# A change to a kernel

A Trainium2 kernel in Tile for eight cores. Each change is traced through the code before it is run; then its result is given, and at the end why.

## The inputs

From the reference program:

~~~python
D_MODEL = 2048
BATCH = 1
SEQ = 512
DEPTH = 1
D_MIX = D_MODEL
ATT_WIDTH = D_MIX // 2
ATT_HEADS = 16
ATT_HEAD_DIM = ATT_WIDTH // ATT_HEADS
DILATED_PATTERNS = ((128, 1), (512, 4), (2048, 16))
GLA_WIDTH = D_MIX - ATT_WIDTH
GLA_HEADS = 4
GLA_KEY_WIDTH = GLA_WIDTH // 2
GLA_DK = GLA_KEY_WIDTH // GLA_HEADS
GLA_DV = GLA_WIDTH // GLA_HEADS
GLA_GATE_RANK = 16
GLA_GATE_NORM = 16.0
GLA_CHUNK = 64
REL_BUCKETS = 32
REL_MAX_DIST = 1024
EPS = 1e-6
NEG_INF = -1e30
PROJ_SIZES = (ATT_WIDTH, ATT_WIDTH, ATT_WIDTH, ATT_WIDTH,
              GLA_KEY_WIDTH, GLA_KEY_WIDTH, GLA_WIDTH, GLA_WIDTH,
              GLA_GATE_RANK, GLA_GATE_RANK)
PROJ_COLS = int(sum(PROJ_SIZES))
PROJ_SPLITS = [int(s) for s in np.cumsum(PROJ_SIZES)[:-1]]
kernel_name = "hybrid_dilated_attn_gla_block"
_drawn_inputs = setup_float32
def setup_float32(seed: int = 0) -> dict:
    key = jax.random.key(0)
    ks = jax.random.split(key, 14)
    f32 = jnp.float32
    x = jax.random.normal(ks[0], (BATCH, SEQ, D_MODEL), f32)
    c = jax.random.normal(ks[1], (BATCH, D_MODEL), f32)
    w_cond = jax.random.normal(ks[2], (DEPTH, D_MODEL, 3 * D_MODEL), f32) * (0.5 * D_MODEL ** -0.5)
    b_cond = jax.random.normal(ks[3], (DEPTH, 3 * D_MODEL), f32) * 0.02
    w_in = jax.random.normal(ks[4], (DEPTH, D_MODEL, PROJ_COLS), f32) * (D_MODEL ** -0.5)
    gla_gate_up_fwd = jax.random.normal(ks[5], (DEPTH, GLA_GATE_RANK, GLA_KEY_WIDTH), f32) * (GLA_GATE_RANK ** -0.5)
    gla_gate_bias_fwd = jax.random.normal(ks[6], (DEPTH, GLA_KEY_WIDTH), f32) * 0.01
    gla_gate_up_bwd = jax.random.normal(ks[7], (DEPTH, GLA_GATE_RANK, GLA_KEY_WIDTH), f32) * (GLA_GATE_RANK ** -0.5)
    gla_gate_bias_bwd = jax.random.normal(ks[8], (DEPTH, GLA_KEY_WIDTH), f32) * 0.01
    gla_norm_gain = 1.0 + 0.02 * jax.random.normal(ks[9], (DEPTH, GLA_WIDTH), f32)
    rel_bias = jax.random.normal(ks[10], (REL_BUCKETS, ATT_HEADS), f32) * 0.5
    w_out = jax.random.normal(ks[11], (DEPTH, D_MIX, D_MODEL), f32) * (D_MIX ** -0.5)
    final_gain = 1.0 + 0.02 * jax.random.normal(ks[12], (D_MODEL,), f32)
    return {"x": x, "c": c, "w_cond": w_cond, "b_cond": b_cond, "w_in": w_in,
            "gla_gate_up_fwd": gla_gate_up_fwd, "gla_gate_bias_fwd": gla_gate_bias_fwd,
            "gla_gate_up_bwd": gla_gate_up_bwd, "gla_gate_bias_bwd": gla_gate_bias_bwd,
            "gla_norm_gain": gla_norm_gain, "rel_bias": rel_bias, "w_out": w_out,
            "final_gain": final_gain}
def setup_float32(seed=0):
    import zlib
    import numpy as np
    out = dict(_drawn_inputs(seed))
    spreads = {}
    factors = {'b_cond': 3.817,
     'gla_gate_up_fwd': 3.991,
     'gla_gate_bias_fwd': 49.709,
     'gla_gate_up_bwd': 3.325,
     'gla_gate_bias_bwd': 42.043,
     'gla_norm_gain': 29.018,
     'rel_bias': 5.499,
     'final_gain': 8.358}
    for name, (base, spread) in spreads.items():
        noise = np.random.default_rng([zlib.crc32(name.encode()), seed]).standard_normal(out[name].shape)
        drawn = base * np.exp(spread * noise) if base else spread * noise
        out[name] = __import__('jax').numpy.asarray(drawn.astype(out[name].dtype))
    for name, factor in factors.items():
        out[name] = (out[name] * factor).astype(out[name].dtype)
    return out
def setup_inputs():
    return {k: jnp.asarray(v).astype(jnp.bfloat16) for k, v in setup_float32(0).items()}
~~~

## The kernel

This version passes the check below.

~~~python
import numpy as np
import ml_dtypes
from concourse import mybir
import concourse.bass as bass
BF = mybir.dt.bfloat16
F32 = mybir.dt.float32
U16 = mybir.dt.uint16
ACT = mybir.ActivationFunctionType
ALU = mybir.AluOpType
GROUP = [list(range(8))]
EPS = 1e-6
def input_shard_spec():
    return {}
def _bucket(rel):
    n = np.abs(rel)
    large = 8 + (np.log(np.maximum(n, 1) / 8) / np.log(1024 / 8) * 8).astype(np.int32)
    large = np.minimum(large, 15)
    return np.where(rel > 0, 16, 0) + np.where(n < 8, n, large)
def _constants():
    delta = np.arange(1024) - 511
    bucket = _bucket(delta)
    onehot = np.zeros((32, 1024), np.float32)
    onehot[bucket, np.arange(1024)] = 1.0
    count = (np.abs(delta) <= 64).astype(np.int32)
    count += (delta % 4 == 0) & (np.abs(delta) <= 256)
    count += delta % 16 == 0
    logc = np.where(count > 0, np.log(np.maximum(count, 1)), -1e30).astype(np.float32)
    j = np.arange(128)[:, None]
    i = np.arange(128)[None, :]
    bf = ml_dtypes.bfloat16
    tri = np.stack([np.eye(128), np.eye(128)[::-1], j <= i, j >= i, (j - i) % 64 == 0], axis=1).astype(bf)
    return onehot.astype(bf), np.stack([logc, logc]), tri
def kernel(tc, ins, outs):
    nc = tc.nc
    onehot_d, logc_d, tri_d = [nc.inline_tensor(a, name=n) for a, n in zip(_constants(), ("onehot", "logc", "tri"))]
    fdram = nc.dram_tensor("fdram", [2, 2, 1024], BF)
    x = ins["x"][0]
    wc = ins["w_cond"][0].rearrange("(p j) n -> p j n", j=16)
    wi = ins["w_in"][0].rearrange("(k p) n -> p k n", p=128)
    wo_d = ins["w_out"][0].rearrange("(k p) n -> p k n", p=128)
    out = outs[0][0]
    pid = nc.sync.partition_id()
    pidg = nc.gpsimd.partition_id()
    pidv = nc.vector.partition_id()
    nc.scalar.preload_act_table_set("natural_log_exp_and_others")
    def after(a, b, kind=mybir.DependencyClass.Sync):
        tc.add_manual_dep(a.ins, b.ins.name, mybir.DependencyInfo(kind, mybir.DependencyReason.DATA), reason="pace")
    def order(a, b):
        after(a, b, mybir.DependencyClass.NoSync)
    with tc.sbuf_pool(name="sb", bufs=1) as sb, tc.psum_pool(name="ps", bufs=2) as ps:
        def T(shape, dt, name, bufs=1, tag=None):
            return sb.tile(shape, dt, name=name, bufs=bufs, tag=tag or name)
        def acc(shape, name):
            return ps.tile(shape, F32, name=name, tag="acc", bufs=4)
        def sps(shape, name):
            return ps.tile(shape, F32, name=name, tag="s", bufs=2)
        def trp(shape, name):
            return ps.tile(shape, BF, name=name, tag="tr", bufs=2)
        fl = T([2, 2, 1024], F32, "fl", tag="hT")
        xab = [T([128, 8, 4, 2, 64], BF, f"xab{i}", tag=f"xab{i}") for i in range(2)]
        mod = T([128, 8, 4], F32, "mod")
        ssg = T([128, 8, 4], F32, "ssg")
        aall = [T([128, 8, 128], BF, f"aall{b}") for b in range(4)]
        zall = [T([128, 8, 258], U16, f"zall{b}") for b in range(4)]
        x1 = T([128, 1024], BF, "x1")
        for h in range(2):
            nc.sync.dma_start(out=x1[h * 64:(h + 1) * 64, :], in_=x[bass.ds(pid * 64, 64), h * 1024:(h + 1) * 1024])
        tri = T([128, 5, 128], BF, "tri")
        nc.scalar.dma_start(out=tri[:], in_=tri_d[:, :, :])
        ident, flip = tri[:, 0, :], tri[:, 1, :]
        cT = T([128, 16], BF, "cT")
        nc.scalar.dma_start(out=cT[:], in_=ins["c"][0].rearrange("(p j) -> p j", j=16))
        wcs = T([128, 16, 512], BF, "wcs", tag="big")
        for h in range(4):
            js = slice(4 * h, 4 * h + 4)
            for lo, off in ((256, 0), (0, 2048)):
                nc.sync.dma_start(out=wcs[:, js, lo:lo + 256], in_=wc[:, js, bass.ds(pid * 256 + off, 256)])
        brow = T([1, 2, 256], BF, "brow")
        nc.gpsimd.dma_start(out=brow[:], in_=ins["b_cond"][0:1].rearrange("o (t n) -> o t n", t=3)[:, 0:2, bass.ds(pidg * 256, 256)])
        rel = T([32, 2], BF, "rel")
        nc.gpsimd.dma_start(out=rel[:], in_=ins["rel_bias"][:, bass.ds(pidg * 2, 2)])
        onehot = T([32, 1024], BF, "onehot")
        nc.gpsimd.dma_start(out=onehot[:], in_=onehot_d[:, :])
        logc = fl[:, 1]
        nc.gpsimd.dma_start(out=logc, in_=logc_d[:, :])
        up = T([33, 2, 128], BF, "up")
        nc.vector.memset(up[:], 0.0)
        ones = T([1, 1], BF, "ones")
        nc.vector.memset(ones[:], 1.0)
        zero4 = T([128, 4], BF, "zero4")
        nc.vector.memset(zero4[:], 0.0)
        epst = T([128, 1], F32, "epst")
        nc.vector.memset(epst[:], EPS)
        lns = T([128, 1], F32, "lns")
        nc.vector.memset(lns[:], float(np.log(128.0 ** -0.5)))
        nhalf = T([128, 4], F32, "nhalf")
        nc.vector.memset(nhalf[:], -0.5)
        lrT = T([33, 512], BF, "lrT")
        nc.vector.memset(lrT[32:33, :], 1.0)
        pair = T([128, 128], F32, "pair")
        nc.vector.tensor_copy(pair[:], tri[:, 4, :])
        ce = T([128, 16], F32, "ce")
        nc.scalar.activation(ce[:], cT[:], ACT.Exp, scale=-1.0)
        nc.vector.tensor_scalar_add(ce[:], ce[:], 1.0)
        nc.vector.reciprocal(ce[:], ce[:])
        sc = T([128, 16], BF, "sc")
        nc.vector.tensor_mul(sc[:], ce[:], cT[:])
        sq = T([128, 1024], BF, "sq")
        ssx = T([128, 1], F32, "ssx")
        rx = T([128, 1], F32, "rx")
        nc.scalar.activation(sq[:], x1[:], ACT.Square, accum_out=ssx[:])
        pss = sps([128, 1], "pss")
        nc.tensor.matmul(pss[:], pair[:], ssx[:], start=True, stop=True)
        nc.scalar.activation(rx[:], pss[:], ACT.Ln, bias=epst[:], scale=1.0 / 2048)
        nc.scalar.activation(rx[:], rx[:], ACT.Exp, scale=-0.5)
        xn = T([128, 1024], BF, "xn")
        nc.vector.tensor_scalar(xn[:], x1[:], rx[:], None, ALU.mult)
        xT1 = [T([128, 4, 128], BF, f"xT1{i}") for i in range(2)]
        for i in range(2):
            tp = trp([128, 4, 128], "tp")
            for j in range(4):
                itp = nc.tensor.transpose(tp[:, j, :], xn[:, (4 * i + j) * 128:(4 * i + j + 1) * 128], ident)
            if i == 0:
                nc.vector.tensor_copy(xT1[i][:], tp[:])
            else:
                nc.scalar.copy(xT1[i][:], tp[:])
        gqk = T([128, 8, 512], BF, "gqk")
        gall = T([128, 8, 512], BF, "gall")
        shared = [t[:] for t in (*xab, mod, gqk, ssg, gall, *aall, *zall)]
        with tc.collective(replica_groups=GROUP, shared_outs=shared, sems=14) as cc:
            sems = iter(cc.sems)
            def send(dst, srct):
                sem = next(sems)
                n = cc.remote_dma_broadcast_einops(dst, srct, remote_sem=sem, repeat="R p f -> S p R f")
                return lambda: cc.wait_inc(sem, n, acquire=[dst])
            rx0 = send(xab[0][:].rearrange("p r a b c -> p r (a b c)"), xT1[0][:].rearrange("p a b -> p (a b)"))
            pm = sps([128, 4], "pm")
            order(nc.tensor.matmul(pm[:], ident, zero4[:], start=True, stop=False, skip_group_check=True), itp)
            bro = [brow[:, 1, 0:128], brow[:, 1, 128:256], brow[:, 0, 0:128], brow[:, 0, 128:256]]
            for n in range(4):
                nc.tensor.matmul(pm[:, n:n + 1], bro[n], ones[:], start=False, stop=False, skip_group_check=True)
            for j in range(16):
                for n in range(4):
                    ipm = nc.tensor.matmul(pm[:, n:n + 1], wcs[:, j, n * 128:(n + 1) * 128], sc[:, j:j + 1],
                                     start=False, stop=(j == 15 and n == 3), skip_group_check=True)
            mod1 = T([128, 4], F32, "mod1")
            nc.vector.tensor_scalar_add(mod1[:, 0:2], pm[:, 0:2], 1.0)
            modi = nc.vector.tensor_copy(mod1[:, 2:4], pm[:, 2:4])
            rmod = send(mod[:], mod1[:])
            rx1 = send(xab[1][:].rearrange("p r a b c -> p r (a b c)"), xT1[1][:].rearrange("p a b -> p (a b)"))
            hcol = (pidg // 2) * 128
            nc.gpsimd.dma_start(out=up[0:16, 0, :], in_=ins["gla_gate_up_fwd"][0, :, bass.ds(hcol, 128)])
            nc.gpsimd.dma_start(out=up[16:32, 1, :], in_=ins["gla_gate_up_bwd"][0, :, bass.ds(hcol, 128)])
            nc.gpsimd.dma_start(out=up[32:33, 0, :], in_=ins["gla_gate_bias_fwd"][0:1, bass.ds(hcol, 128)])
            nc.gpsimd.dma_start(out=up[32:33, 1, :], in_=ins["gla_gate_bias_bwd"][0:1, bass.ds(hcol, 128)])
            rx0()
            rmod()
            rx1()
            def wload(name, off, gate=None):
                w = T([128, 16, 128], BF, name, tag="w", bufs=3)
                i = nc.sync.dma_start(out=w[:], in_=wi[:, :, bass.ds(off, 128)])
                if gate is not None:
                    after(i, gate)
                return w
            wT1 = T([128, 16, 160], BF, "wT1")
            for lo in (0, 4):
                for base in (lo, lo + 8):
                    ks = slice(base, base + 4)
                    i = nc.sync.dma_start(out=wT1[:, ks, 0:128], in_=wi[:, ks, bass.ds(pid * 128 + 5120, 128)])
                    after(i, modi)
                if lo == 0:
                    after(nc.sync.dma_start(out=wT1[:, :, 128:160], in_=wi[:, :, 7168:7200]), modi)
            wg1 = wload("wg1", (pid % 2) * 512 + (pid // 2) * 128 + 4096)
            waq = wload("waq", pid * 128)
            wak = wload("wak", pid * 128 + 1024)
            w2 = T([128, 2, 16, 128], BF, "w2", tag="xab1")
            wgg, wav = w2[:, 0], w2[:, 1]
            fsb = fl[:, 0]
            fh = T([2, 1024], BF, "fh", tag="D", bufs=2)
            flo = T([2, 1024], BF, "flo", tag="D", bufs=2)
            for hf in range(2):
                cols = slice(hf * 512, (hf + 1) * 512)
                pf = sps([2, 512], "pf")
                order(nc.tensor.matmul(pf[:], rel[:], onehot[:, cols], start=True, stop=True), ipm)
                order(nc.vector.tensor_add(fsb[:, cols], pf[:], logc[:, cols]), modi)
            nc.vector.tensor_copy(fh[:], fsb)
            nc.vector.tensor_tensor(flo[:], fsb, fh[:], ALU.subtract)
            nc.gpsimd.dma_start(out=fdram[:, 0, :], in_=fh[:])
            nc.gpsimd.dma_start(out=fdram[:, 1, :], in_=flo[:])
            KORDER = [k + 8 * h for k in range(8) for h in range(2)]
            hT = T([128, 16, 512], BF, "hT")
            for n, kt in enumerate(KORDER):
                src_ = xab[(kt % 8) // 4][:, :, kt % 4, kt // 8, :]
                dst = hT[:, kt, :].rearrange("p (r t) -> p r t", r=8)
                s1, s2 = mod[:, kt // 2, kt % 2:kt % 2 + 1], mod[:, kt // 2, 2 + kt % 2:3 + kt % 2]
                if n % 3 == 2:
                    nc.scalar.activation(dst, src_, ACT.Identity, bias=s2, scale=s1)
                else:
                    nc.vector.tensor_scalar(dst, src_, s1, s2, ALU.mult, ALU.add)
            wt = T([128, 512], BF, "wt")
            nc.vector.memset(wt[:], 0.0)
            wf = sps([128, 512], "wf")
            for n in range(10):
                order(nc.tensor.matmul(wf[:], wt[:, 0:128], wt[:], start=(n == 0), stop=(n == 9)), ipm)
            pT1 = [acc([128, 160], "pT1") for _ in range(4)]
            for n, kt in enumerate(KORDER):
                for b in range(4):
                    nc.tensor.matmul(pT1[b][:], hT[:, kt, b * 128:(b + 1) * 128], wT1[:, kt, :], start=(n == 0), stop=(n == 15))
            gv = T([128, 4, 128], BF, "gv")
            lr = T([128, 4, 32], BF, "lr")
            for b in range(4):
                nc.vector.tensor_copy(lr[:, b, :], pT1[b][:, 128:160])
                nc.scalar.copy(gv[:, b, :], pT1[b][:, 0:128])
            def colproj(w, p):
                for n, kt in enumerate(KORDER):
                    nc.tensor.matmul(p[:], w[:, kt, :], hT[:, kt, :], start=(n == 0), stop=(n == 15))
                return p
            pl = trp([32, 512], "pl")
            for b in range(4):
                nc.tensor.transpose(pl[:, b * 128:(b + 1) * 128], lr[:, b, :], ident)
            nc.vector.tensor_copy(lrT[0:32, :], pl[:])
            pzs = []
            for d in range(2):
                pz = acc([128, 512], "pz")
                nc.tensor.matmul(pz[:], up[:, d, :], lrT[:], start=True, stop=True)
                u = T([128, 512], F32, "u", bufs=2)
                nc.vector.tensor_scalar(u[:], pz[:], -1.0, 40.0, ALU.mult, ALU.min)
                nc.scalar.activation(u[:], u[:], ACT.Exp)
                nc.scalar.activation(u[:], u[:], ACT.Ln, bias=1.0)
                pzs.append((pz, u))
            fac = {}
            for d in range(2):
                pz, u = pzs[d]
                g = T([128, 512], F32, "g", bufs=2)
                nc.vector.scalar_tensor_tensor(g[:], pz[:], -1.0, u[:], ALU.mult, ALU.max)
                cs = T([128, 513], F32, f"cs{d}")
                nc.vector.memset(cs[:, 0:1], 0.0)
                nc.vector.tensor_tensor_scan(cs[:, 1:513], g[:], g[:], 0.0, ALU.add, ALU.bypass)
                C = cs[:, 1:513] if d == 0 else cs[:, 0:512]
                m = T([128, 4], F32, f"m{d}")
                nc.vector.tensor_copy(m[:], cs[:, 64:512:128])
                D = T([128, 4, 128], F32, "D", bufs=2)
                nc.vector.tensor_tensor(D[:], C.rearrange("p (c i) -> p c i", c=4), m[:].unsqueeze(2).to_broadcast([128, 4, 128]), ALU.subtract)
                sq_ = -1.0 / 16 if d == 0 else 1.0 / 16
                fq = T([128, 512], BF, f"fq{d}")
                fk = T([128, 512], BF, f"fk{d}")
                nc.scalar.activation(fk[:], D[:].rearrange("p c i -> p (c i)"), ACT.Exp, scale=-sq_)
                nc.scalar.activation(fq[:], D[:].rearrange("p c i -> p (c i)"), ACT.Exp, scale=sq_, bias=lns[:])
                dm = T([128, 3], F32, f"dm{d}")
                nc.vector.tensor_tensor(dm[:], m[:, 1:4], m[:, 0:3], ALU.subtract)
                f = T([128, 3], F32, f"f{d}")
                nc.scalar.activation(f[:], dm[:], ACT.Exp, scale=-1.0 / 16)
                fac[d] = (fq, fk, f)
            nc.sync.dma_start(out=wgg, in_=wi[:, :, bass.ds(pid * 128 + 6144, 128)])
            pg = colproj(wg1, sps([128, 512], "pg"))
            gqk1 = T([128, 512], BF, "gqk1")
            nc.scalar.copy(gqk1[:], pg[:])
            rgqk = send(gqk[:], gqk1[:])
            rgqk()
            Rall = T([128, 2, 2, 896], BF, "R", tag="xab0")
            nc.gpsimd.dma_start(out=Rall[:], in_=bass.AP(fdram, 0, [[1, 128], [1024, 4], [1, 896]]))
            pq = colproj(waq, acc([128, 512], "pq"))
            aq = T([128, 512], BF, "aq")
            iaq = nc.scalar.activation(aq[:], pq[:], ACT.Copy, scale=0.125)
            after(nc.sync.dma_start(out=wav, in_=wi[:, :, bass.ds(pid * 128 + 2048, 128)]), iaq)
            pk = colproj(wak, acc([128, 512], "pk"))
            ak = T([128, 512], BF, "ak")
            iak = nc.scalar.copy(ak[:], pk[:])
            wg = T([128, 16, 256], BF, "wg")
            after(nc.sync.dma_start(out=wg[:], in_=wc[:, :, bass.ds(pid * 256 + 4096, 256)]), iak)
            wo = T([128, 16, 256], BF, "wo")
            after(nc.sync.dma_start(out=wo[:], in_=wo_d[:, :, bass.ds(pid * 256, 256)]), iak)
            wag = wload("wag", pid * 128 + 3072, iak)
            bg = T([128, 256], BF, "bg")
            after(nc.sync.dma_start(out=bg[:], in_=ins["b_cond"][0:1, bass.ds(pid * 256 + 4096, 256)].to_broadcast([128, 256])), iak)
            gn = T([128, 128], BF, "gn")
            after(nc.sync.dma_start(out=gn[:], in_=ins["gla_norm_gain"][0:1, bass.ds(pid * 128, 128)].to_broadcast([128, 128])), iak)
            fg = T([128, 256], BF, "fg")
            after(nc.sync.dma_start(out=fg[:], in_=ins["final_gain"][bass.ds(pid * 256, 256)].unsqueeze(0).to_broadcast([128, 256])), iak)
            xs = T([128, 4, 256], BF, "xs")
            after(nc.sync.dma_start(out=xs[:], in_=x.rearrange("(b p) d -> p b d", p=128)[:, :, bass.ds(pid * 256, 256)]), iak)
            big2 = T([128, 8192], BF, "big2", tag="big")
            PTall = big2[:, 0:4096].rearrange("p (u k t) -> p u k t", u=8, k=4)
            Mall = big2[:, 4096:4096 + 3584].bitcast(F32).rearrange("p (h j) -> p h j", h=2)
            M = []
            for h in range(2):
                t = Mall[:, h]
                for hf in range(2):
                    cols = slice(hf * 448, (hf + 1) * 448)
                    pM = sps([128, 448], "pM")
                    nc.tensor.matmul(pM[:], flip, Rall[:, h, 0, cols], start=True, stop=False)
                    nc.tensor.matmul(pM[:], flip, Rall[:, h, 1, cols], start=False, stop=True)
                    nc.scalar.copy(t[:, cols], pM[:])
                M.append(t)
            PTs, rds = {}, {}
            def scores(b, h):
                hp = slice(h * 64, h * 64 + 64)
                s = sps([128, 512], "s")
                nc.tensor.matmul(s[:], aq[hp, b * 128:(b + 1) * 128], ak[hp, :], start=True, stop=True)
                sbt = T([128, 512], F32, "sbt", bufs=2)
                nm = T([128, 1], F32, "nm", bufs=4)
                i = nc.vector.tensor_tensor_reduce(sbt[:], s[:], M[h][:, 384 - 128 * b:896 - 128 * b], -1.0, 3e38, ALU.add, ALU.min, accum_out=nm[:])
                order(i, iqt[1])
                P = T([128, 512], BF, "P", bufs=2)
                den = T([128, 1], F32, "den", bufs=8)
                nc.scalar.activation(P[:], sbt[:], ACT.Exp, bias=nm[:], scale=-1.0, accum_out=den[:])
                ptp = trp([128, 512], "ptp")
                for k in range(4):
                    nc.tensor.transpose(ptp[:, k * 128:(k + 1) * 128], P[:, k * 128:(k + 1) * 128], ident)
                PT = PTall[:, 2 * b + h]
                if h == 0:
                    nc.vector.tensor_copy(PT.rearrange("p a b -> p (a b)"), ptp[:])
                else:
                    nc.scalar.copy(PT.rearrange("p a b -> p (a b)"), ptp[:])
                rd = T([128, 1], F32, "rd", bufs=8)
                nc.vector.reciprocal(rd[:], den[:])
                PTs[b, h], rds[b, h] = PT, rd
            p2 = pidv // 2 * 2
            o_ps = acc([128, 4, 128], "o_ps")
            qts, atts, Ss = {}, {}, {}
            iqt = []
            def gla_dir(d):
                fq, fk, f = fac[d]
                qt = T([128, 512], BF, f"qt{d}")
                kt_ = T([128, 512], BF, f"kt{d}")
                nc.vector.tensor_mul(kt_[:], gqk[:, bass.ds(p2 + 1, 1), :].rearrange("p a f -> p (a f)"), fk[:])
                iqt.append(nc.vector.tensor_mul(qt[:], gqk[:, bass.ds(p2, 1), :].rearrange("p a f -> p (a f)"), fq[:]))
                seq = [0, 1, 2] if d == 0 else [3, 2, 1]
                pt = trp([128, 4, 128], "pt")
                for c in seq:
                    nc.tensor.transpose(pt[:, c, :], kt_[:, c * 128:(c + 1) * 128], ident)
                kk = T([128, 4, 128], BF, f"kk{d}")
                lo = min(seq)
                nc.scalar.copy(kk[:, lo:lo + 3, :], pt[:, lo:lo + 3, :])
                pa = acc([128, 4, 128], "pa")
                for c in range(4):
                    cc_ = slice(c * 128, (c + 1) * 128)
                    nc.tensor.matmul(pa[:, c, :], kt_[:, cc_], qt[:, cc_], start=True, stop=True)
                att = T([128, 4, 128], BF, f"att{d}")
                nc.vector.scalar_tensor_tensor(att[:], pa[:], 3e38, tri[:, 2 + d:3 + d, :].to_broadcast([128, 4, 128]), ALU.min, ALU.mult)
                pkv = acc([128, 4, 128], "pkv")
                for c in seq:
                    nc.tensor.matmul(pkv[:, c, :], kk[:, c, :], gv[:, c, :], start=True, stop=True)
                S = T([128, 4, 128], BF, f"S{d}")
                U = None
                for n, c in enumerate(seq):
                    fi = c if d == 0 else c - 1
                    Un = T([128, 128], F32, "U", bufs=4)
                    if U is None:
                        nc.vector.tensor_copy(Un[:], pkv[:, c, :])
                    else:
                        fp = seq[n - 1] if d == 0 else seq[n - 1] - 1
                        nc.vector.scalar_tensor_tensor(Un[:], U[:], f[:, fp:fp + 1], pkv[:, c, :], ALU.mult, ALU.add)
                    U = Un
                    tgt = c + 1 if d == 0 else c - 1
                    nc.vector.tensor_scalar(S[:, tgt, :], U[:], f[:, fi:fi + 1], None, ALU.mult)
                qts[d], atts[d], Ss[d] = qt, att, S
            av = T([128, 4, 128], BF, "av")
            sag = T([128, 4, 128], F32, "sag")
            sgg = T([128, 4, 128], F32, "sgg")
            gb = T([128, 4, 128], F32, "gb")
            def tokproj(w, b):
                p = acc([128, 128], "pT2")
                for n, kt in enumerate(KORDER):
                    nc.tensor.matmul(p[:], hT[:, kt, b * 128:(b + 1) * 128], w[:, kt, :], start=(n == 0), stop=(n == 15))
                return p
            def gated(p, dst, b):
                th = T([128, 128], F32, "th", bufs=2)
                nc.scalar.activation(th[:], p[:], ACT.Tanh, scale=0.5)
                nc.vector.scalar_tensor_tensor(dst[:, b, :], th[:], 1.0, p[:], ALU.add, ALU.mult)
            gla_dir(0)
            gla_dir(1)
            for b in range(4):
                gated(tokproj(wgg, b), sgg, b)
                nc.vector.tensor_tensor(gb[:, b, :], sgg[:, b, :], gn[:], ALU.mult)
                if b < 2:
                    scores(0, b)
            for c in range(4):
                ops = [(atts[0][:, c, :], gv[:, c, :]), (atts[1][:, c, :], gv[:, c, :])]
                if c > 0:
                    ops.append((qts[0][:, c * 128:(c + 1) * 128], Ss[0][:, c, :]))
                if c < 3:
                    ops.append((qts[1][:, c * 128:(c + 1) * 128], Ss[1][:, c, :]))
                for n, (l, r) in enumerate(ops):
                    nc.tensor.matmul(o_ps[:, c, :], l, r, start=(n == 0), stop=(n == len(ops) - 1))
            ssg1 = T([128, 4], F32, "ssg1")
            for c in range(4):
                junk = T([128, 128], BF, "junk", bufs=2)
                nc.scalar.activation(junk[:], o_ps[:, c, :], ACT.Square, accum_out=ssg1[:, c:c + 1])
            send(ssg[:], ssg1[:])()
            og = T([128, 4, 128], F32, "og")
            nc.vector.tensor_tensor(og[:], o_ps[:], gb[:], ALU.mult)
            for b in range(4):
                p = tokproj(wav, b)
                nc.scalar.activation(av[:, b, :], p[:], ACT.Copy, scale=0.5)
                if b < 2:
                    scores(1, b)
            crep = T([128, 16, 128], BF, "crep")
            nc.gpsimd.tensor_copy(crep[:], sc[:].unsqueeze(2).to_broadcast([128, 16, 128]))
            pgate = acc([128, 256], "pgate")
            for j in range(16):
                nc.tensor.matmul(pgate[:], crep[:, j, :], wg[:, j, :], start=(j == 0), stop=(j == 15))
            gate = T([128, 256], F32, "gate")
            nc.vector.tensor_add(gate[:], pgate[:], bg[:])
            def fold(eng, kts):
                for kt in kts:
                    eng.tensor_tensor(wo[:, kt, :], wo[:, kt, :], gate[:], ALU.mult)
            vg = T([128, 4], F32, "vg")
            ivg = nc.vector.tensor_tensor(vg[:], ssg[:, bass.ds(p2, 1), :].rearrange("p a f -> p (a f)"),
                                    ssg[:, bass.ds(p2 + 1, 1), :].rearrange("p a f -> p (a f)"), ALU.add)
            nc.vector.tensor_scalar(vg[:], vg[:], 4.0 / 256, 4.0 * EPS, ALU.mult, ALU.add)
            rg = T([128, 4], F32, "rg")
            nc.gpsimd.tensor_tensor(rg[:], vg[:], nhalf[:], ALU.pow)
            gf = T([128, 4, 128], BF, "gf")
            for c in range(4):
                nc.vector.tensor_scalar(gf[:, c, :], og[:, c, :], rg[:, c:c + 1], None, ALU.mult)
            ptg = trp([128, 512], "ptg")
            for c in range(4):
                nc.tensor.transpose(ptg[:, c * 128:(c + 1) * 128], gf[:, c, :], ident)
            gT = T([128, 512], BF, "gT")
            nc.vector.tensor_copy(gT[:], ptg[:])
            send(gall[:], gT[:])()
            last = cc.last_trigger
            fold(nc.gpsimd, range(8, 16))
            fold(nc.vector, range(0, 8))
            def attn(b):
                gated(tokproj(wag, b), sag, b)
                a = T([128, 128], BF, "a", bufs=2)
                for h in range(2):
                    hp = slice(h * 64, h * 64 + 64)
                    oa = sps([128, 64], "oa")
                    for k in range(4):
                        nc.tensor.matmul(oa[:], PTs[b, h][:, k, :], av[:, k, hp], start=(k == 0), stop=(k == 3))
                    nc.vector.scalar_tensor_tensor(a[:, hp], oa[:], rds[b, h][:], sag[:, b, hp], ALU.mult, ALU.mult)
                pta = trp([128, 128], "pta")
                nc.tensor.transpose(pta[:], a[:], ident)
                aT = T([128, 128], BF, "aT", bufs=2)
                nc.scalar.copy(aT[:], pta[:])
                send(aall[b][:], aT[:])()
            def proj_out(b):
                p = acc([128, 256], "py")
                nc.tensor.matmul(p[:], ident, xs[:, b, :], start=True, stop=False)
                for kt in range(8):
                    nc.tensor.matmul(p[:], gall[:, kt, b * 128:(b + 1) * 128], wo[:, 8 + kt, :], start=False, stop=False)
                for kt in range(8):
                    nc.tensor.matmul(p[:], aall[b][:, kt, :], wo[:, kt, :], start=False, stop=(kt == 7))
                z = T([128, 258], U16, "z", bufs=4)
                nc.vector.tensor_tensor(z[:, 0:256].bitcast(BF), p[:], fg[:], ALU.mult)
                junk2 = T([128, 256], BF, "junk2", bufs=2)
                nc.scalar.activation(junk2[:], p[:], ACT.Square, accum_out=z[:, 256:258].bitcast(F32))
                send(zall[b][:], z[:])()
            for b in range(4):
                attn(b)
                if b < 2:
                    scores(b + 2, 0)
                    scores(b + 2, 1)
                if b > 0:
                    proj_out(b - 1)
            proj_out(3)
            for b in range(4):
                st = T([128, 1], F32, "st", bufs=4)
                nc.vector.tensor_reduce(st[:], zall[b][:, :, 256:258].bitcast(F32), axis=mybir.AxisListType.XY, op=ALU.add)
                nc.scalar.activation(st[:], st[:], ACT.Sqrt, bias=epst[:], scale=1.0 / 2048)
                rr = T([128, 1], F32, "rr", bufs=4)
                nc.vector.reciprocal(rr[:], st[:])
                ot = T([128, 8, 256], BF, "ot", tag="w", bufs=3)[:]
                nc.vector.tensor_scalar(ot, zall[b][:, :, 0:256].bitcast(BF), rr[:], None, ALU.mult)
                nc.sync.dma_start(out=out[b * 128:(b + 1) * 128, :], in_=ot.rearrange("p a f -> p (a f)"))
~~~

## The check

Each version is built for the chip and then run in the instruction-level simulator with its race detector on. The run must end, and the outputs must be finite and agree with the reference within bounds. A version can fail by a data race, a semaphore race, a deadlock, NaN or inf, wrong values, a read of memory that it has not written, or a refusal by the build. The simulator fills memory that was never written with NaN and refuses most reads of bytes that still belong to an earlier tile. Tile gives a tile its slot at its first write; tiles of one tag take their slots in the order in which the code first writes them, while other ready work may be reordered; a deadlock over slots is found when the kernel is built. The race detector takes semaphore waits and drains, with what follows from them, as order. Queue order serves between TensorE's matmuls and transposes, except in the row-tile case below; on another engine it does not order a compute instruction's write after an earlier compute instruction's read, whatever the distance. It also counts as data races, when nothing orders them, two engines on one PSUM bank and 32-partition quadrant, reads included; two matmuls from different row tiles of one tiling mode into one bank and quadrant; and two Pool instructions in which different Q7 cores both read or both write the same 16 partitions, the cores being counted from each operand's start partition. A wait on an engine's compute instruction covers its earlier compute instructions. Most reads of SBUF or PSUM bytes last written under another tensor's name are refused, padding included.

## Change 1, to the kernel above

~~~diff
--- before.py
+++ after.py
@@ -56,7 +56,6 @@
             return ps.tile(shape, F32, name=name, tag="s", bufs=2)
         def trp(shape, name):
             return ps.tile(shape, BF, name=name, tag="tr", bufs=2)
-        fl = T([2, 2, 1024], F32, "fl", tag="hT")
         xab = [T([128, 8, 4, 2, 64], BF, f"xab{i}", tag=f"xab{i}") for i in range(2)]
         mod = T([128, 8, 4], F32, "mod")
         ssg = T([128, 8, 4], F32, "ssg")
@@ -81,8 +80,11 @@
         nc.gpsimd.dma_start(out=rel[:], in_=ins["rel_bias"][:, bass.ds(pidg * 2, 2)])
         onehot = T([32, 1024], BF, "onehot")
         nc.gpsimd.dma_start(out=onehot[:], in_=onehot_d[:, :])
-        logc = fl[:, 1]
-        nc.gpsimd.dma_start(out=logc, in_=logc_d[:, :])
+        logc = []
+        for hf in range(2):
+            t = T([2, 512], F32, "logc", tag="g", bufs=2)
+            nc.gpsimd.dma_start(out=t[:], in_=logc_d[:, hf * 512:(hf + 1) * 512])
+            logc.append(t)
         up = T([33, 2, 128], BF, "up")
         nc.vector.memset(up[:], 0.0)
         ones = T([1, 1], BF, "ones")
@@ -143,6 +145,8 @@
                 for n in range(4):
                     ipm = nc.tensor.matmul(pm[:, n:n + 1], wcs[:, j, n * 128:(n + 1) * 128], sc[:, j:j + 1],
                                      start=False, stop=(j == 15 and n == 3), skip_group_check=True)
+                if j == 11:
+                    ipm11 = ipm
             mod1 = T([128, 4], F32, "mod1")
             nc.vector.tensor_scalar_add(mod1[:, 0:2], pm[:, 0:2], 1.0)
             modi = nc.vector.tensor_copy(mod1[:, 2:4], pm[:, 2:4])
@@ -167,26 +171,14 @@
                 for base in (lo, lo + 8):
                     ks = slice(base, base + 4)
                     i = nc.sync.dma_start(out=wT1[:, ks, 0:128], in_=wi[:, ks, bass.ds(pid * 128 + 5120, 128)])
-                    after(i, modi)
+                    after(i, ipm11 if lo == 0 else modi)
                 if lo == 0:
-                    after(nc.sync.dma_start(out=wT1[:, :, 128:160], in_=wi[:, :, 7168:7200]), modi)
+                    after(nc.sync.dma_start(out=wT1[:, :, 128:160], in_=wi[:, :, 7168:7200]), ipm11)
             wg1 = wload("wg1", (pid % 2) * 512 + (pid // 2) * 128 + 4096)
             waq = wload("waq", pid * 128)
             wak = wload("wak", pid * 128 + 1024)
             w2 = T([128, 2, 16, 128], BF, "w2", tag="xab1")
             wgg, wav = w2[:, 0], w2[:, 1]
-            fsb = fl[:, 0]
-            fh = T([2, 1024], BF, "fh", tag="D", bufs=2)
-            flo = T([2, 1024], BF, "flo", tag="D", bufs=2)
-            for hf in range(2):
-                cols = slice(hf * 512, (hf + 1) * 512)
-                pf = sps([2, 512], "pf")
-                order(nc.tensor.matmul(pf[:], rel[:], onehot[:, cols], start=True, stop=True), ipm)
-                order(nc.vector.tensor_add(fsb[:, cols], pf[:], logc[:, cols]), modi)
-            nc.vector.tensor_copy(fh[:], fsb)
-            nc.vector.tensor_tensor(flo[:], fsb, fh[:], ALU.subtract)
-            nc.gpsimd.dma_start(out=fdram[:, 0, :], in_=fh[:])
-            nc.gpsimd.dma_start(out=fdram[:, 1, :], in_=flo[:])
             KORDER = [k + 8 * h for k in range(8) for h in range(2)]
             hT = T([128, 16, 512], BF, "hT")
             for n, kt in enumerate(KORDER):
@@ -196,7 +188,19 @@
                 if n % 3 == 2:
                     nc.scalar.activation(dst, src_, ACT.Identity, bias=s2, scale=s1)
                 else:
-                    nc.vector.tensor_scalar(dst, src_, s1, s2, ALU.mult, ALU.add)
+                    ihT = nc.vector.tensor_scalar(dst, src_, s1, s2, ALU.mult, ALU.add)
+            fh = T([2, 1024], BF, "fh", tag="D", bufs=2)
+            flo = T([2, 1024], BF, "flo", tag="D", bufs=2)
+            for hf in range(2):
+                cols = slice(hf * 512, (hf + 1) * 512)
+                pf = sps([2, 512], "pf")
+                order(nc.tensor.matmul(pf[:], rel[:], onehot[:, cols], start=True, stop=True), ipm)
+                fs = T([2, 512], F32, "fs", tag="u", bufs=2)
+                order(nc.vector.tensor_add(fs[:], pf[:], logc[hf][:]), ihT)
+                nc.vector.tensor_copy(fh[:, cols], fs[:])
+                nc.vector.tensor_tensor(flo[:, cols], fs[:], fh[:, cols], ALU.subtract)
+            nc.gpsimd.dma_start(out=fdram[:, 0, :], in_=fh[:])
+            nc.gpsimd.dma_start(out=fdram[:, 1, :], in_=flo[:])
             wt = T([128, 512], BF, "wt")
             nc.vector.memset(wt[:], 0.0)
             wf = sps([128, 512], "wf")
@@ -205,15 +209,17 @@
             pT1 = [acc([128, 160], "pT1") for _ in range(4)]
             for n, kt in enumerate(KORDER):
                 for b in range(4):
-                    nc.tensor.matmul(pT1[b][:], hT[:, kt, b * 128:(b + 1) * 128], wT1[:, kt, :], start=(n == 0), stop=(n == 15))
+                    iT1 = nc.tensor.matmul(pT1[b][:], hT[:, kt, b * 128:(b + 1) * 128], wT1[:, kt, :], start=(n == 0), stop=(n == 15))
             gv = T([128, 4, 128], BF, "gv")
             lr = T([128, 4, 32], BF, "lr")
             for b in range(4):
                 nc.vector.tensor_copy(lr[:, b, :], pT1[b][:, 128:160])
                 nc.scalar.copy(gv[:, b, :], pT1[b][:, 0:128])
-            def colproj(w, p):
+            def colproj(w, p, prev=None):
                 for n, kt in enumerate(KORDER):
-                    nc.tensor.matmul(p[:], w[:, kt, :], hT[:, kt, :], start=(n == 0), stop=(n == 15))
+                    i = nc.tensor.matmul(p[:], w[:, kt, :], hT[:, kt, :], start=(n == 0), stop=(n == 15))
+                    if n == 0 and prev is not None:
+                        order(i, prev)
                 return p
             pl = trp([32, 512], "pl")
             for b in range(4):
@@ -224,15 +230,15 @@
                 pz = acc([128, 512], "pz")
                 nc.tensor.matmul(pz[:], up[:, d, :], lrT[:], start=True, stop=True)
                 u = T([128, 512], F32, "u", bufs=2)
-                nc.vector.tensor_scalar(u[:], pz[:], -1.0, 40.0, ALU.mult, ALU.min)
-                nc.scalar.activation(u[:], u[:], ACT.Exp)
+                nc.scalar.activation(u[:], pz[:], ACT.Abs)
+                nc.scalar.activation(u[:], u[:], ACT.Exp, scale=-1.0)
                 nc.scalar.activation(u[:], u[:], ACT.Ln, bias=1.0)
                 pzs.append((pz, u))
             fac = {}
             for d in range(2):
                 pz, u = pzs[d]
                 g = T([128, 512], F32, "g", bufs=2)
-                nc.vector.scalar_tensor_tensor(g[:], pz[:], -1.0, u[:], ALU.mult, ALU.max)
+                nc.vector.scalar_tensor_tensor(g[:], pz[:], 0.0, u[:], ALU.min, ALU.subtract)
                 cs = T([128, 513], F32, f"cs{d}")
                 nc.vector.memset(cs[:, 0:1], 0.0)
                 nc.vector.tensor_tensor_scan(cs[:, 1:513], g[:], g[:], 0.0, ALU.add, ALU.bypass)
@@ -241,7 +247,7 @@
                 nc.vector.tensor_copy(m[:], cs[:, 64:512:128])
                 D = T([128, 4, 128], F32, "D", bufs=2)
                 nc.vector.tensor_tensor(D[:], C.rearrange("p (c i) -> p c i", c=4), m[:].unsqueeze(2).to_broadcast([128, 4, 128]), ALU.subtract)
-                sq_ = -1.0 / 16 if d == 0 else 1.0 / 16
+                sq_ = 1.0 / 16 if d == 0 else -1.0 / 16
                 fq = T([128, 512], BF, f"fq{d}")
                 fk = T([128, 512], BF, f"fk{d}")
                 nc.scalar.activation(fk[:], D[:].rearrange("p c i -> p (c i)"), ACT.Exp, scale=-sq_)
@@ -249,10 +255,10 @@
                 dm = T([128, 3], F32, f"dm{d}")
                 nc.vector.tensor_tensor(dm[:], m[:, 1:4], m[:, 0:3], ALU.subtract)
                 f = T([128, 3], F32, f"f{d}")
-                nc.scalar.activation(f[:], dm[:], ACT.Exp, scale=-1.0 / 16)
+                nc.scalar.activation(f[:], dm[:], ACT.Exp, scale=1.0 / 16)
                 fac[d] = (fq, fk, f)
             nc.sync.dma_start(out=wgg, in_=wi[:, :, bass.ds(pid * 128 + 6144, 128)])
-            pg = colproj(wg1, sps([128, 512], "pg"))
+            pg = colproj(wg1, sps([128, 512], "pg"), iT1)
             gqk1 = T([128, 512], BF, "gqk1")
             nc.scalar.copy(gqk1[:], pg[:])
             rgqk = send(gqk[:], gqk1[:])
@@ -282,16 +288,6 @@
             big2 = T([128, 8192], BF, "big2", tag="big")
             PTall = big2[:, 0:4096].rearrange("p (u k t) -> p u k t", u=8, k=4)
             Mall = big2[:, 4096:4096 + 3584].bitcast(F32).rearrange("p (h j) -> p h j", h=2)
-            M = []
-            for h in range(2):
-                t = Mall[:, h]
-                for hf in range(2):
-                    cols = slice(hf * 448, (hf + 1) * 448)
-                    pM = sps([128, 448], "pM")
-                    nc.tensor.matmul(pM[:], flip, Rall[:, h, 0, cols], start=True, stop=False)
-                    nc.tensor.matmul(pM[:], flip, Rall[:, h, 1, cols], start=False, stop=True)
-                    nc.scalar.copy(t[:, cols], pM[:])
-                M.append(t)
             PTs, rds = {}, {}
             def scores(b, h):
                 hp = slice(h * 64, h * 64 + 64)
@@ -319,6 +315,7 @@
             o_ps = acc([128, 4, 128], "o_ps")
             qts, atts, Ss = {}, {}, {}
             iqt = []
+            st1 = {}
             def gla_dir(d):
                 fq, fk, f = fac[d]
                 qt = T([128, 512], BF, f"qt{d}")
@@ -335,8 +332,14 @@
                 pa = acc([128, 4, 128], "pa")
                 for c in range(4):
                     cc_ = slice(c * 128, (c + 1) * 128)
-                    nc.tensor.matmul(pa[:, c, :], kt_[:, cc_], qt[:, cc_], start=True, stop=True)
+                    ia = nc.tensor.matmul(pa[:, c, :], kt_[:, cc_], qt[:, cc_], start=True, stop=True)
                 att = T([128, 4, 128], BF, f"att{d}")
+                st1[d] = (pa, att, kk, seq)
+                qts[d], atts[d] = qt, att
+                return ia
+            def gla_states(d):
+                pa, att, kk, seq = st1[d]
+                f = fac[d][2]
                 nc.vector.scalar_tensor_tensor(att[:], pa[:], 3e38, tri[:, 2 + d:3 + d, :].to_broadcast([128, 4, 128]), ALU.min, ALU.mult)
                 pkv = acc([128, 4, 128], "pkv")
                 for c in seq:
@@ -354,7 +357,7 @@
                     U = Un
                     tgt = c + 1 if d == 0 else c - 1
                     nc.vector.tensor_scalar(S[:, tgt, :], U[:], f[:, fi:fi + 1], None, ALU.mult)
-                qts[d], atts[d], Ss[d] = qt, att, S
+                Ss[d] = S
             av = T([128, 4, 128], BF, "av")
             sag = T([128, 4, 128], F32, "sag")
             sgg = T([128, 4, 128], F32, "sgg")
@@ -369,7 +372,19 @@
                 nc.scalar.activation(th[:], p[:], ACT.Tanh, scale=0.5)
                 nc.vector.scalar_tensor_tensor(dst[:, b, :], th[:], 1.0, p[:], ALU.add, ALU.mult)
             gla_dir(0)
-            gla_dir(1)
+            ipa = gla_dir(1)
+            M = []
+            for h in range(2):
+                t = Mall[:, h]
+                for hf in range(2):
+                    cols = slice(hf * 448, (hf + 1) * 448)
+                    pM = sps([128, 448], "pM")
+                    order(nc.tensor.matmul(pM[:], flip, Rall[:, h, 0, cols], start=True, stop=False), ipa)
+                    nc.tensor.matmul(pM[:], flip, Rall[:, h, 1, cols], start=False, stop=True)
+                    nc.scalar.copy(t[:, cols], pM[:])
+                M.append(t)
+            gla_states(0)
+            gla_states(1)
             for b in range(4):
                 gated(tokproj(wgg, b), sgg, b)
                 nc.vector.tensor_tensor(gb[:, b, :], sgg[:, b, :], gn[:], ALU.mult)
@@ -401,10 +416,9 @@
             for j in range(16):
                 nc.tensor.matmul(pgate[:], crep[:, j, :], wg[:, j, :], start=(j == 0), stop=(j == 15))
             gate = T([128, 256], F32, "gate")
-            nc.vector.tensor_add(gate[:], pgate[:], bg[:])
+            igate = nc.vector.tensor_add(gate[:], pgate[:], bg[:])
             def fold(eng, kts):
-                for kt in kts:
-                    eng.tensor_tensor(wo[:, kt, :], wo[:, kt, :], gate[:], ALU.mult)
+                return [eng.tensor_tensor(wo[:, kt, :], wo[:, kt, :], gate[:], ALU.mult) for kt in kts]
             vg = T([128, 4], F32, "vg")
             ivg = nc.vector.tensor_tensor(vg[:], ssg[:, bass.ds(p2, 1), :].rearrange("p a f -> p (a f)"),
                                     ssg[:, bass.ds(p2 + 1, 1), :].rearrange("p a f -> p (a f)"), ALU.add)
@@ -413,16 +427,18 @@
             nc.gpsimd.tensor_tensor(rg[:], vg[:], nhalf[:], ALU.pow)
             gf = T([128, 4, 128], BF, "gf")
             for c in range(4):
-                nc.vector.tensor_scalar(gf[:, c, :], og[:, c, :], rg[:, c:c + 1], None, ALU.mult)
+                igf = nc.vector.tensor_scalar(gf[:, c, :], og[:, c, :], rg[:, c:c + 1], None, ALU.mult)
             ptg = trp([128, 512], "ptg")
             for c in range(4):
                 nc.tensor.transpose(ptg[:, c * 128:(c + 1) * 128], gf[:, c, :], ident)
             gT = T([128, 512], BF, "gT")
             nc.vector.tensor_copy(gT[:], ptg[:])
             send(gall[:], gT[:])()
-            last = cc.last_trigger
-            fold(nc.gpsimd, range(8, 16))
-            fold(nc.vector, range(0, 8))
+            order(igate, ivg)
+            for i in fold(nc.gpsimd, range(8, 16)):
+                order(i, cc.last_trigger)
+            for i in fold(nc.vector, range(0, 8)):
+                order(i, igf)
             def attn(b):
                 gated(tokproj(wag, b), sag, b)
                 a = T([128, 128], BF, "a", bufs=2)
@@ -433,13 +449,14 @@
                         nc.tensor.matmul(oa[:], PTs[b, h][:, k, :], av[:, k, hp], start=(k == 0), stop=(k == 3))
                     nc.vector.scalar_tensor_tensor(a[:, hp], oa[:], rds[b, h][:], sag[:, b, hp], ALU.mult, ALU.mult)
                 pta = trp([128, 128], "pta")
-                nc.tensor.transpose(pta[:], a[:], ident)
+                ipta = nc.tensor.transpose(pta[:], a[:], ident)
                 aT = T([128, 128], BF, "aT", bufs=2)
-                nc.scalar.copy(aT[:], pta[:])
+                iaT = nc.scalar.copy(aT[:], pta[:])
                 send(aall[b][:], aT[:])()
+                return ipta, iaT
             def proj_out(b):
                 p = acc([128, 256], "py")
-                nc.tensor.matmul(p[:], ident, xs[:, b, :], start=True, stop=False)
+                order(nc.tensor.matmul(p[:], ident, xs[:, b, :], start=True, stop=False), ipta)
                 for kt in range(8):
                     nc.tensor.matmul(p[:], gall[:, kt, b * 128:(b + 1) * 128], wo[:, 8 + kt, :], start=False, stop=False)
                 for kt in range(8):
@@ -447,16 +464,15 @@
                 z = T([128, 258], U16, "z", bufs=4)
                 nc.vector.tensor_tensor(z[:, 0:256].bitcast(BF), p[:], fg[:], ALU.mult)
                 junk2 = T([128, 256], BF, "junk2", bufs=2)
-                nc.scalar.activation(junk2[:], p[:], ACT.Square, accum_out=z[:, 256:258].bitcast(F32))
+                order(nc.scalar.activation(junk2[:], p[:], ACT.Square, accum_out=z[:, 256:258].bitcast(F32)), iaT)
                 send(zall[b][:], z[:])()
             for b in range(4):
-                attn(b)
+                ipta, iaT = attn(b)
                 if b < 2:
                     scores(b + 2, 0)
                     scores(b + 2, 1)
-                if b > 0:
-                    proj_out(b - 1)
-            proj_out(3)
+            for b in range(4):
+                proj_out(b)
             for b in range(4):
                 st = T([128, 1], F32, "st", bufs=4)
                 nc.vector.tensor_reduce(st[:], zall[b][:, :, 256:258].bitcast(F32), axis=mybir.AxisListType.XY, op=ALU.add)
~~~

### Trace

1. Hunks in order.
 - `fl` (tag "hT") is removed.
 - `logc` becomes two [2,512] F32 tiles in tag "g" (bufs=2), filled from halves of `logc_d`.
 - `ipm11` names the last `pm` matmul of j=11. The first half of the `wT1` loads and its 32-column tail wait on it instead of `modi`.
 - The bias block moves behind `hT`, with `fs` in tag "u", `fh`/`flo` in "D", and its adds ordered after `ihT`.
 - `colproj` gets `prev`; `pg` is ordered after `iT1`.
 - Gates: Abs, Exp(-), Ln; `g` and three scales change sign.
 - The M block (tag "s", `big2`) moves behind both `gla_dir` calls, and `gla_dir` is split, so the "acc" order becomes pa0, pa1, pkv0, pkv1.
 - `igate` is ordered after `ivg`, and the folds after `cc.last_trigger` or `igf`.
 - All `proj_out` calls follow all `attn` calls, with edges to `ipta` and `iaT`.

2. Space and `hT`. Tag "hT" was sized by `hT` (16*512*2 = 16 KiB) and not by `fl` (8 KiB). Tags "g" and "u" already hold 2 KiB slots, and [2,512] F32 is 2 KiB. No tag grows. `hT` now waits for no earlier occupant.

3. Tag "g": logc0, logc1, g0, g1. Does g0 on VectorE overwrite logc0 with only VectorE queue order after the read by `tensor_add(fs[:], pf[:], logc[hf][:])`? Tag "u" runs fs0, fs1, u0, u1. `activation(u[:], pz[:], ACT.Abs)` for d=0 takes fs0's slot, so ScalarE must wait for fs0's last reader, the `flo` subtract. That subtract follows the add through `fs`. g0 then waits for u0's Ln. The chain is add0, flo0, Abs0, Ln0, g0, each link a wait; d=1 has the same chain with logc1 and fs1. The read and the write are ordered.

4. Names and bytes. `logc[0]` and `logc[1]` are filled by DMAs from columns 0:512 and 512:1024. `fs` is written whole before use. `fh[:, cols]` and `flo[:, cols]` cover 0:512 and 512:1024, so both DMAs to `fdram` read full tiles. g0 and u0 are written on all 128 partitions before any read. D0 takes the `fh` slot only after its DMA has read it.

5. Tag "s" at the start: pss, pm, pf0, pf1, wf, pg. pf1 needs `pm` released, by `modi`. wf needs pf0 released, by its add, which now follows `ihT`. In the loop n=15 gives 15 % 3 = 0, so `ihT` is the VectorE instruction of n=15. Does `hT` need wf or pf? It reads only `xab` and `mod`. So `hT` completes, the adds run, then wf, then pg. There is no cycle. pf's K=32 row tile and wf's full array may share a bank over time, but the VectorE read stands between them with waits.

6. `wT1` waits. `after(i, ipm11 if lo == 0 else modi)` only removes delay. `wT1` has its own tag, so an earlier write reaches nobody else's bytes, and its readers wait on the DMAs.

7. Gate arithmetic. Before, g = max(-z, ln(1+exp(min(-z,40)))), the positive -log sigmoid. Now u = ln(1+exp(-|z|)), and `scalar_tensor_tensor(g[:], pz[:], 0.0, u[:], ALU.min, ALU.subtract)` gives min(z,0)-u = log sigmoid(z). For z=3: u=0.0486, g=-0.0486; old +0.0486. For z=-3: g=-3.0486; old +3.0486. The scan, `m`, `D` and `dm` all negate. `sq_` flips, so `fk` (scale -sq_) and `fq` both keep their values, and `f` uses +1/16. Nothing was left unflipped: `lns` is independent. The exponential's argument is at most 0, so there is no overflow.

8. Abs and PSUM. The Trainium skill's ScalarE page lists abs among the cheap functions present in every table set. ScalarE now reads `pz` and VectorE reads it later; could the two reads meet in one bank? g reads `u`, which comes from the Abs, so VectorE's read follows ScalarE's completion. The stt has one PSUM input, `pz`, and `u` in SBUF.

9. Tag "acc", four slots: pT1 x4, pz0, pz1, pq, pk, pa0, pa1, pkv0, pkv1, then the four `wgg` pT2, then `o_ps` at its first write. pa0, pa1, pkv0 and pkv1 may all be live, which is exactly four. Does pkv0 need a fifth? pz0 and pz1 go by the g's, pq and pk by ScalarE copies into `aq` and `ak`; none depends on pa. pT2 waits for pa0, released by att0's stt, which needs only pa0 and `tri`. The tags close. `f = fac[d][2]`, `kk` and `seq` reach `gla_states` through `st1`; `Ss[d]` is set before the `o_ps` loop.

10. M moved. "s" now runs pg, pM x4, s. `order(..., ipa)` puts them after the last pa matmul on TensorE, and pa depends on `gqk`, not on M. `M` is filled before `scores(0, 0)`. Column windows run from 0 (b=3) to 896 (b=0), inside Mall's 896. `big2` is first written by these copies, after `wcs`'s last matmul.

11. `order(igate, ivg)` points to an instruction traced later. Is there a loop? `ivg` reads `ssg`, whose sends come from `ssg1`, from `o_ps`. `o_ps` is written before `pgate`, and its matmuls need att, qt, S and gv, never `gate`. Across cores the `ssg` send also never needs `gate`. `pgate` keeps one "acc" slot until `igate`; `vg` and `rg` use no PSUM. The edge is acyclic, and scheduling happens when the context is left, so both ends are known.

12. Folds. VectorE folds follow `igf`, which needs `og` and `rg`; `rg` is a Pool pow on `vg`. Pool folds follow the trigger of the `gall` send, which needs `gT` from `ptg` and `gf`, not from any fold. `wo[:, 8 + kt, :]` and `wo[:, kt, :]` are read after both folds by data. All Pool operands start at partition 0, so each core keeps its own 16. The engine and handle type of `cc.last_trigger` are not printed; the earlier line only stored it.

13. Tail. sends: xab x2, mod, gqk, ssg, gall, aall x4, zall x4 = 14, equal to `sems=14`, one each. All cores run the same order. `ipta, iaT = attn(b)` sets the enclosing names, so `proj_out` sees those of b=3: TensorE after TensorE, ScalarE after ScalarE. attn(3) needs `PTs[3, h]`, made by `scores(3, ...)` after attn(1). `a` and `aT` still rotate over two slots in the same order, and py follows the four wag pT2 in "acc". No attn reads a `proj_out` result or waits for a slot that a `proj_out` tile holds, so the edges cannot close a loop. `z` has four slots for four uses, and `ot` reuses "w" slots once wag's projections are done.

14. Forecast: every suspicion closed. The riskiest new access is g's write over `logc`'s slot, closed by `nc.scalar.activation(u[:], pz[:], ACT.Abs)` taking fs's slot. The remaining doubt is the backward edge on `igate` and the unseen `cc.last_trigger`. A pass is expected.

Verdict before the run: it passes the check (chance of passing: 86 in 100).

### Result

The version passed the check.

## Why change 1 passed

A near version deadlocked:

~~~text
concourse.bass_interp.DeadlockException: Deadlock detected!
Tile wf_321 (needed by I-322, InstMatmult from kernel.py::206) is waiting for a slot of tag 's' of pool 'ps' (bufs=2); all of that tag's slots are held by pf_309, pf_312.
Tile hT_290 (needed by I-293, InstActivation from kernel.py::187) is waiting for a slot of tag 'hT' (without tag= or offset=, a tile's tag is its name) of pool 'sb' (bufs=1); all of that tag's slots are held by fl_107.
Tile w2_289 (needed by I-462, InstDMACopy from kernel.py::258) is waiting for a slot of tag 'xab1' of pool 'sb' (bufs=1); all of that tag's slots are held by xab1_109.
[cut]
~~~

From that version to this one:

~~~diff
--- before.py
+++ after.py
@@ -57,5 +57,4 @@
         def trp(shape, name):
             return ps.tile(shape, BF, name=name, tag="tr", bufs=2)
-        fl = T([2, 2, 1024], F32, "fl", tag="hT")
         xab = [T([128, 8, 4, 2, 64], BF, f"xab{i}", tag=f"xab{i}") for i in range(2)]
         mod = T([128, 8, 4], F32, "mod")
@@ -82,6 +81,9 @@
         onehot = T([32, 1024], BF, "onehot")
         nc.gpsimd.dma_start(out=onehot[:], in_=onehot_d[:, :])
-        logc = fl[:, 1]
-        nc.gpsimd.dma_start(out=logc, in_=logc_d[:, :])
+        logc = []
+        for hf in range(2):
+            t = T([2, 512], F32, "logc", tag="g", bufs=2)
+            nc.gpsimd.dma_start(out=t[:], in_=logc_d[:, hf * 512:(hf + 1) * 512])
+            logc.append(t)
         up = T([33, 2, 128], BF, "up")
         nc.vector.memset(up[:], 0.0)
@@ -188,5 +190,4 @@
                 else:
                     ihT = nc.vector.tensor_scalar(dst, src_, s1, s2, ALU.mult, ALU.add)
-            fsb = fl[:, 0]
             fh = T([2, 1024], BF, "fh", tag="D", bufs=2)
             flo = T([2, 1024], BF, "flo", tag="D", bufs=2)
@@ -195,7 +196,8 @@
                 pf = sps([2, 512], "pf")
                 order(nc.tensor.matmul(pf[:], rel[:], onehot[:, cols], start=True, stop=True), ipm)
-                order(nc.vector.tensor_add(fsb[:, cols], pf[:], logc[:, cols]), ihT)
-            nc.vector.tensor_copy(fh[:], fsb)
-            nc.vector.tensor_tensor(flo[:], fsb, fh[:], ALU.subtract)
+                fs = T([2, 512], F32, "fs", tag="u", bufs=2)
+                order(nc.vector.tensor_add(fs[:], pf[:], logc[hf][:]), ihT)
+                nc.vector.tensor_copy(fh[:, cols], fs[:])
+                nc.vector.tensor_tensor(flo[:, cols], fs[:], fh[:, cols], ALU.subtract)
             nc.gpsimd.dma_start(out=fdram[:, 0, :], in_=fh[:])
             nc.gpsimd.dma_start(out=fdram[:, 1, :], in_=flo[:])
~~~

The likeliest break was a slot cycle around `hT`, because `order(nc.vector.tensor_add(fs[:], pf[:], logc[hf][:]), ihT)` holds the bias adds behind the last VectorE write of `hT`. Here `hT` has its tag to itself: `fl` is gone, `logc` uses tag "g" and `fs` uses tag "u". `hT` therefore needs only `xab` and `mod`. The adds then free `pf`, and `wf` and `pg` follow.

The near version kept `fl = T([2, 2, 1024], F32, "fl", tag="hT")` with one slot, and its adds into `fsb`, which read `logc` from `fl`, already waited on `ihT`. `ihT` needs the slot; `fl` frees it only after its last accessors, the adds and the `fh`/`flo` operations behind them. The message shows this: `hT_290` waits on `fl_107`. The stalled adds keep `pf_309` and `pf_312`, so `wf_321` waits; `w2_289` waits on `xab1_109`, which the `hT` instructions still have to read.

The kernel before change 1 also shared that slot, but its adds were ordered after `modi`, which does not need `hT`. The deciding rule, that a tile waits until a holder of its tag is released when all of that tag's slots are held, comes from the stated check and the message. Tile found the cycle at build time, so no program reached a chip.

The trace in hindsight. The forecast was right. Steps 2 and 5 decided it: "`hT` now waits for no earlier occupant", and `hT` "reads only `xab` and `mod`", while the adds wait on `ihT`.

No step that the verdict rests on is false. Step 9 words one path loosely: `f` reaches `gla_states` through `fac`, and only `pa`, `att`, `kk` and `seq` come through `st1`. Recounted: tag "hT" 16 KiB against 8 KiB for `fl`, tags "g" and "u" 2 KiB, 14 sends, windows 0 to 896, `ihT` at n=15.

Step 14 names the `g` slot as the riskiest place, though the near version broke at the `hT` slot. Step 12 rested on `cc.last_trigger`, whose type is not printed. The result settles that doubt and the backward edge on `igate` for the build and the simulator; nothing about the chip follows from it.

To carry over. When a change orders an instruction after the writes of a tile, check whether that instruction must still read or write an earlier tile in the same single-slot tag; if so, the later tile can never get its slot.
